# A change to a kernel

A Trainium2 kernel in Tile for eight cores. Each change is traced through the code before it is run; then its result is given, and at the end why.

## The inputs

From the reference program:

~~~python
D_MODEL = 2048
BATCH = 1
SEQ = 256
DEPTH = 1
GRID_W = 64
CTX_LEN = 256
MIX_W = D_MODEL
GDN_W = MIX_W // 2
HYENA_W = MIX_W - GDN_W
GDN_HEADS = 8
GDN_HEAD_DIM = GDN_W // GDN_HEADS
GDN_CONV = 5
GDN_CHUNK = 64
HYENA_CONV = 3
HYENA_EMB = 33
HYENA_FILTER_W = 64
HYENA_DECAY_TARGET = 1e-2
HYENA_FAST_PCT = 0.3
HYENA_SLOW_PCT = 1.5
D_FF = ((8 * D_MODEL // 3 + 255) // 256) * 256
EPS = 1e-6
COL_K = 0
COL_V = COL_K + GDN_W
COL_Q = COL_V + GDN_W
COL_BETA = COL_Q + GDN_W
COL_Z = COL_BETA + 4 * GDN_HEADS
COL_HY = COL_Z + GDN_W
IN_COLS = COL_HY + 3 * HYENA_W
kernel_name = "hybrid_gdn_hyena_prefix_dit_block"
~~~

The reference program's inputs, by name, type and shape, before any split over the cores:

~~~text
x: bfloat16 [1, 256, 2048]
c: bfloat16 [1, 2048]
ctx: bfloat16 [1, 256, 2048]
c_ctx: bfloat16 [2048]
w_mod: bfloat16 [1, 2048, 12288]
b_mod: bfloat16 [1, 12288]
norm_pre_mix: bfloat16 [1, 2048]
norm_post_mix: bfloat16 [1, 2048]
norm_pre_ffn: bfloat16 [1, 2048]
norm_post_ffn: bfloat16 [1, 2048]
w_in: bfloat16 [1, 2048, 7200]
conv_qkv: bfloat16 [1, 5, 3072]
a_log: bfloat16 [1, 2, 8]
dt_bias: bfloat16 [1, 2, 8]
gdn_norm: bfloat16 [1, 128]
conv_hy: bfloat16 [1, 3, 3072]
conv_hy_b: bfloat16 [1, 3072]
filt_w1: bfloat16 [1, 33, 64]
filt_b1: bfloat16 [1, 64]
filt_freq1: bfloat16 [1, 64]
filt_w2: bfloat16 [1, 64, 64]
filt_b2: bfloat16 [1, 64]
filt_freq2: bfloat16 [1, 64]
filt_w3: bfloat16 [1, 64, 64]
filt_b3: bfloat16 [1, 64]
filt_freq3: bfloat16 [1, 64]
filt_w4: bfloat16 [1, 64, 2048]
hyena_bias: bfloat16 [1, 1024]
w_out: bfloat16 [1, 2048, 2048]
w_gate: bfloat16 [1, 2048, 5632]
w_up: bfloat16 [1, 2048, 5632]
w_down: bfloat16 [1, 5632, 2048]
~~~

## The kernel

This version passes the check below. Parts that the changes do not touch are left out, as marked.

~~~python
import math
import numpy as np
import concourse.bass as bass
import concourse.tile as tile
from concourse import mybir
_ALL = ("core_a", "core_b", "hbm")
_GROUPS = [list(range(8))]
BF = mybir.dt.bfloat16
F32 = mybir.dt.float32
ACT = mybir.ActivationFunctionType
OP = mybir.AluOpType
AX = mybir.AxisListType
EPS = 1e-6
BIG = 1e30
def input_shard_spec():
    return {
        "w_gate": (None, None, _ALL),
        "w_up": (None, None, _ALL),
        "w_down": (None, _ALL, None),
        "w_out": (None, None, _ALL),
        "a_log": (None, None, _ALL),
        "dt_bias": (None, None, _ALL),
        "filt_b1": (None, None),
    }
def _consts():
# ... lines 26 to 28 left out
    same = (blk[:, None] == blk[None, :]).astype(np.float32)
    le = (i[:, None] <= i[None, :]).astype(np.float32)
    ge = (i[:, None] >= i[None, :]).astype(np.float32)
    half = np.zeros((2, 128, 128), np.float32)
# ... lines 33 to 41 left out
    ident = np.eye(128, dtype=np.float32)
    ka = np.concatenate(
        [ident, same * le, same * ge, same, half[0], half[1]] + tric + big_e + big_t + [idc] + lvl,
        axis=1).astype(ml_dtypes.bfloat16)
    t = np.arange(256)
    ang = 2 * np.pi / 512.0 * np.outer(t + 0.5, t + 0.5)
    cm = np.cos(ang).astype(np.float32).reshape(2, 128, 256).transpose(1, 0, 2).reshape(128, 512)
    sm = np.sin(ang).astype(np.float32).reshape(2, 128, 256).transpose(1, 0, 2).reshape(128, 512)
    kd = np.concatenate([cm, sm], axis=1).astype(ml_dtypes.bfloat16)
    L = 256
# ... lines 52 to 56 left out
    zt = np.ascontiguousarray(z.T)
# ... lines 58 to 60 left out
    win = np.exp(-t01[:, None] * deltas).astype(np.float32)
# ... lines 62 to 70 left out
    return ka, kd, cols, zt, win, np.eye(8, dtype=np.float32)
def kernel(tc, ins, outs):
    nc = tc.nc
    PE, V, A, G, SP = nc.tensor, nc.vector, nc.scalar, nc.gpsimd, nc.sync
    cka, ckd, ccols, czt, cdel, ceye8 = _consts()
    d_ka = nc.inline_tensor(cka, name="c_ka")
    d_kd = nc.inline_tensor(ckd, name="c_kd")
    d_co = nc.inline_tensor(ccols, name="c_co")
    d_zt = nc.inline_tensor(czt, name="c_zt")
# ... lines 80 to 82 left out
    pid = SP.partition_id()
    pid_a = A.partition_id()
    pid_g = G.partition_id()
    DEP = mybir.DependencyInfo(mybir.DependencyClass.Sync, mybir.DependencyReason.DATA)
    def after(inst, dep):
        tc.add_manual_dep(inst.ins, dep.ins.name, DEP, reason="pace")
    from contextlib import ExitStack
    st = ExitStack()
    with st:
        st.enter_context(tc.manual_schedule(engines={mybir.EngineType.PE}))
        cp = st.enter_context(tc.sbuf_pool(name="cp", bufs=1))
        wk = st.enter_context(tc.sbuf_pool(name="wk", bufs=2))
        pp = st.enter_context(tc.psum_pool(name="pp", bufs=8))
        def S(shape, dt=BF, name=None, tag=None, bufs=None):
            return cp.tile(shape, dt, name=name, tag=tag or name, bufs=bufs)
        def P(shape, dt=F32, name="ps"):
            return pp.tile(shape, dt, name=name, tag="ps", bufs=5)
        def P2(shape, dt=F32, name="ps2"):
            return pp.tile(shape, dt, name=name, tag="pj", bufs=3)
        def flat(ap):
            return ap.rearrange("p a b -> p (a b)")
        cc = S([128, 2, 16], name="cc")
        SP.dma_start(out=cc[:, 0, :], in_=ins["c"][0, :].rearrange("(p k) -> p k", k=16))
        SP.dma_start(out=cc[:, 1, :], in_=ins["c_ctx"][:].rearrange("(p k) -> p k", k=16))
        ka = S([128, cka.shape[1]], BF, name="ka")
        A.dma_start(out=ka[:, 0:128], in_=d_ka[:, 0:128])
        rows = S([16, 128], BF, name="rows")
        rowb = S([29, 128], BF, name="rowb")
        for t in range(2):
            A.dma_start(out=rows[6 * t:6 * t + 6, :],
                        in_=ins["b_mod"][0].rearrange("(s c) -> s c", s=6)[:, bass.ds(pid_a * 256 + 128 * t, 128)])
        A.dma_start(out=rows[12:14, :], in_=ins["norm_pre_mix"][0, bass.ds(pid_a * 256, 256)].rearrange("(a b) -> a b", a=2))
        A.dma_start(out=rows[14:16, :], in_=ins["norm_pre_ffn"][0, bass.ds(pid_a * 256, 256)].rearrange("(a b) -> a b", a=2))
        wmod = ins["w_mod"][0].rearrange("(p k) c -> p k c", k=16)
        big = []
        def bigload(out_, in_, depth=3):
            d = SP.dma_start(out=out_, in_=in_)
            if len(big) >= depth:
                after(d, big[-depth])
            big.append(d)
            return d
        wm = []
        def load_wm(j):
            w = S([128, 16, 256], name="wm%d" % j, tag="wm8", bufs=3)
            for k in range(2):
                bigload(w[:, 8 * k:8 * k + 8, :], wmod[:, 8 * k:8 * k + 8, bass.ds(pid * 256 + 2048 * j, 256)])
            wm.append(w)
        load_wm(0)
        load_wm(1)
        win = ins["w_in"][0].rearrange("(k p) c -> p k c", p=128)
        wb = S([128, 16, 32], name="wb")
        bigload(wb[:], win[:, :, 3072:3104])
        ct = S([128, 2, 2048], name="ct")
        xt = S([128, 2, 2048], name="xt")
        for m in range(2):
            bigload(ct[:, m, :], ins["ctx"][0, m * 128:(m + 1) * 128, :])
        bigload(ka[:, 128:], d_ka[:, 128:])
        ident = ka[:, 0:128]
        b_trif, b_trib, b_same = ka[:, 128:256], ka[:, 256:384], ka[:, 384:512]
        b_tric = ka[:, 768:896].rearrange("p (d c) -> p d c", d=2)
        big_e = ka[:, 896:1024].rearrange("p (d c) -> p d c", d=2)
        big_t = ka[:, 1024:1152].rearrange("p (d c) -> p d c", d=2)
        idc = ka[:, 1152:1216]
        lvl = ka[:, 1216:1600].rearrange("p (l c) -> p l c", l=6)
        for j in range(3):
            A.dma_start(out=rowb[5 * j:5 * j + 5, :], in_=ins["conv_qkv"][0, :, bass.ds(pid_a * 128 + 1024 * j, 128)])
        for j in range(3):
            A.dma_start(out=rowb[15 + 3 * j:18 + 3 * j, :], in_=ins["conv_hy"][0, :, bass.ds(pid_a * 128 + 1024 * j, 128)])
        A.dma_start(out=rowb[24:27, :], in_=ins["conv_hy_b"][0].rearrange("(j c) -> j c", j=3)[:, bass.ds(pid_a * 128, 128)])
        A.dma_start(out=rowb[27:28, :], in_=ins["hyena_bias"][0:1, bass.ds(pid_a * 128, 128)])
        A.dma_start(out=rowb[28:29, :], in_=ins["gdn_norm"][0:1, :])
        frt = S([6, 64], BF, name="frt")
        for j, nme in enumerate(("filt_b1", "filt_freq1", "filt_b2", "filt_freq2", "filt_b3", "filt_freq3")):
            G.dma_start(out=frt[j:j + 1, :], in_=ins[nme][0:1, :])
        zt = S([33, 256], F32, name="zt")
        fw1 = S([33, 64], BF, name="fw1")
        fw2 = S([64, 64], BF, name="fw2")
        fw3 = S([64, 64], BF, name="fw3")
        fw4 = S([64, 2, 128], BF, name="fw4")
        G.dma_start(out=zt[:], in_=d_zt[:, :])
        G.dma_start(out=fw1[:], in_=ins["filt_w1"][0])
        G.dma_start(out=fw2[:], in_=ins["filt_w2"][0])
        G.dma_start(out=fw3[:], in_=ins["filt_w3"][0])
        fw1f = S([33, 64], F32, name="fw1f")
        fw2f = S([64, 64], F32, name="fw2f")
        fw3f = S([64, 64], F32, name="fw3f")
        fw4f = S([64, 256], F32, name="fw4f")
        G.tensor_copy(fw1f[:], fw1[:])
        G.tensor_copy(fw2f[:], fw2[:])
        G.tensor_copy(fw3f[:], fw3[:])
        mhalf = S([128, 8], F32, name="mhalf")
        epst = S([128, 1], F32, name="epst")
        G.memset(mhalf[:], -0.5)
        G.memset(epst[:], EPS)
        G.dma_start(out=fw4[:], in_=ins["filt_w4"][0].rearrange("k (j c) -> k j c", j=2)[:, :, bass.ds(pid_g * 128, 128)])
        onehot = S([128, 8], F32, name="onehot")
        G.dma_start(out=onehot[:], in_=d_eye[bass.ds(pid_g, 1), :].partition_broadcast(128))
        gal = S([128, 2, 2], BF, name="gal")
        G.dma_start(out=gal[:, 0, :], in_=ins["a_log"][:, :, 0].partition_broadcast(128))
        G.dma_start(out=gal[:, 1, :], in_=ins["dt_bias"][:, :, 0].partition_broadcast(128))
        co = S([128, 6], F32, name="co")
        G.dma_start(out=co[:], in_=d_co[:, :])
        fwin = S([128, 2, 128], F32, name="fwin")
        G.dma_start(out=fwin[:], in_=d_del.rearrange("(m p) c -> p m c", p=128)[:, :, bass.ds(pid_g * 128, 128)])
        G.tensor_copy(fw4f[:], flat(fw4[:]))
        cosw, sinw, nsinw = [[co[:, 2 * j:2 * j + 1], co[:, 2 * j + 1:2 * j + 2]] for j in range(3)]
        csl = S([128, 16, 2], BF, name="csl")
        A.activation(csl[:].rearrange("p k v -> p v k"), cc[:], ACT.Silu)
        kf = S([128, 768], F32, name="kf")
        G.tensor_copy(kf[:, 0:640], ka[:, 128:768])
        trif, trib, same = kf[:, 0:128], kf[:, 128:256], kf[:, 256:384]
        half = [kf[:, 384:512], kf[:, 512:640]]
        fps = P([64, 6], BF, "fps")
        PE.transpose(fps[:], frt[:], ident[0:6, 0:6])
        fcol = S([64, 6], F32, name="fcol")
        V.tensor_copy(fcol[:], fps[:])
        fcur = [zt]
        lsins = []
        def flayer(li):
            w = (fw1f, fw2f, fw3f)[li]
            cur = fcur[-1]
            fp = P([64, 256], F32, "fp")
            PE.matmul(fp[:], w[:], cur[:], start=True, stop=True)
            arg = wk.tile([64, 256], F32, name="farg", bufs=1)
            V.tensor_scalar(arg[:], fp[:], fcol[:, 2 * li:2 * li + 1], fcol[:, 2 * li + 1:2 * li + 2], OP.add, OP.mult)
            V.tensor_scalar(arg[:], arg[:], 1.0 / (2 * math.pi), None, OP.mult)
            rnd = wk.tile([64, 256], F32, name="frnd", bufs=1)
            V.tensor_scalar(rnd[:], arg[:], 12582912.0, -12582912.0, OP.add, OP.add)
            V.tensor_tensor(arg[:], arg[:], rnd[:], OP.subtract)
            V.tensor_scalar(arg[:], arg[:], 0.4999999, -0.4999999, OP.min, OP.max)
            nxt = S([64, 256], F32, name="fh%d" % li)
            lsins.append(A.activation(nxt[:], arg[:], ACT.Sin, scale=2 * math.pi))
            fcur.append(nxt)
        flayer(0)
        rps = P([128, 16], BF, "rps")
        PE.transpose(rps[:], rows[:], ident[0:16, 0:16])
        rm = S([128, 16], F32, name="rm")
        V.tensor_copy(rm[:], rps[:])
        def rsqrt(dst, src, mul, add, n):
            V.tensor_scalar(dst, src, mul, add, OP.mult, OP.add)
            return G.tensor_tensor(dst, dst, mhalf[:, 0:n], OP.pow)
        mps = P([128, 4, 2], F32, "mps")
        for t in range(4):
            for k in range(16):
                PE.matmul(mps[:, t, :], wm[t // 2][:, k, (t % 2) * 128:(t % 2 + 1) * 128], csl[:, k, :], start=(k == 0), stop=(k == 15))
        flayer(1)
        modm = S([128, 2, 4], F32, name="modm")
        for t in range(2):
            V.tensor_scalar(modm[:, t, 2:4], mps[:, t, :], rm[:, 6 * t:6 * t + 1], None, OP.add)
            V.tensor_scalar(modm[:, t, 0:2], mps[:, 2 + t, :], rm[:, 6 * t + 1:6 * t + 2], 1.0, OP.add, OP.add)
            lastm = V.tensor_scalar(modm[:, t, 0:2], modm[:, t, 0:2], rm[:, 12 + t:13 + t], None, OP.mult)
        modall = S([128, 8, 8], F32, name="modall")
        def gather(dst, src):
            with tc.collective(replica_groups=_GROUPS, shared_outs=[dst], sems=1) as c_:
                (recv,) = c_.sems
                inc = c_.remote_dma_broadcast_einops(dst, src, remote_sem=recv, repeat="R p f -> S p R f")
                c_.wait_inc(recv, inc, acquire=[dst])
                return c_.last_trigger
        gather(modall[:], flat(modm[:]))
        flayer(2)
        rqs = P([128, 29], BF, "rqs")
        PE.transpose(rqs[:], rowb[:], ident[0:29, 0:29])
        rc = S([128, 29], F32, name="rc")
        V.tensor_copy(rc[:], rqs[:])
        win = ins["w_in"][0].rearrange("(k p) c -> p k c", p=128)
        for m in range(2):
            d = bigload(xt[:, m, :], ins["x"][0, m * 128:(m + 1) * 128, :])
            if m == 0:
                after(d, lastm)
        wcol = {}
        wq = S([128, 7, 16, 128], name="wq", tag="WQ")
        for nme, base in (("k", 0), ("v", 1024), ("q", 2048), ("vh", 4128 + 2048), ("x1", 4128 + 1024), ("x0", 4128), ("z", 3104)):
            w = wq[:, len(wcol)]
            bigload(w, win[:, :, bass.ds(pid * 128 + base, 128)])
            wcol[nme] = w
            if nme == "k":
                kd = S([128, ckd.shape[1]], BF, name="kd")
                A.dma_start(out=kd[:], in_=d_kd[:, :])
                cm = kd[:, 0:512].rearrange("p (a f) -> p a f", a=2)
                sm = kd[:, 512:1024].rearrange("p (a f) -> p a f", a=2)
        rbc = S([128, 4, 256], BF, name="rbc")
        G.dma_start(out=rbc[:, 0:2, :], in_=ins["b_mod"][0:1].rearrange("o (s c) -> o s c", s=6)[:, 2:6:3, bass.ds(pid_g * 256, 256)].partition_broadcast(128))
        G.dma_start(out=rbc[:, 2, :], in_=ins["norm_post_mix"][0:1, bass.ds(pid_g * 256, 256)].partition_broadcast(128))
        G.dma_start(out=rbc[:, 3, :], in_=ins["norm_post_ffn"][0:1, bass.ds(pid_g * 256, 256)].partition_broadcast(128))
        hT = S([128, 16, 512], name="hT")
        rr = S([128, 4], F32, name="rr")
        ssq = S([128, 4], F32, name="ssq")
        pows = []
        def layernorm(si, src):
            for m in range(2):
                i = 2 * si + m
                if m == 0:
                    junk = hT[:, 0:8, 256 * si:256 * si + 256]
                    A.activation(junk, src[:, m, :].rearrange("p (a b) -> p a b", b=256), ACT.Square, accum_out=ssq[:, i:i + 1])
                else:
                    junk = hT[:, 8:16, 256 * si:256 * si + 256]
                    sv = src[:, m, :].rearrange("p (a b) -> p a b", b=256)
                    V.scalar_tensor_tensor(junk, sv, 1.0, sv, OP.mult, OP.mult, accum_out=ssq[:, i:i + 1])
            i = 2 * si
            pows.append(rsqrt(rr[:, i:i + 2], ssq[:, i:i + 2], 1.0 / 2048, EPS, 2))
            dr = []
            for m in range(2):
                d_ = wk.tile([128, 128], BF, name="drr", bufs=4)
                V.tensor_scalar(d_[:], ident, rr[:, i + m:i + m + 1], None, OP.mult)
                dr.append(d_)
            vi = 1 - si
            for k2 in range(8):
                tp = P([128, 2, 256], F32, "tp")
                for kk_ in range(2):
                    k = 2 * k2 + kk_
                    for m in range(2):
                        PE.matmul(tp[:, kk_, m * 128:(m + 1) * 128], src[:, m, k * 128:(k + 1) * 128], dr[m][:], start=True, stop=True)
                for kk_ in range(2):
                    sl = slice(4 * kk_ + vi, 4 * kk_ + vi + 1)
                    sl2 = slice(4 * kk_ + 2 + vi, 4 * kk_ + 3 + vi)
                    dst = hT[:, 2 * k2 + kk_, 256 * si:256 * si + 256]
                    if kk_ == 0:
                        A.activation(dst, tp[:, kk_, :], ACT.Identity, scale=modall[:, k2, sl], bias=modall[:, k2, sl2])
                    else:
                        V.tensor_scalar(dst, tp[:, kk_, :], modall[:, k2, sl], modall[:, k2, sl2], OP.mult, OP.add)
                yield
        ones_b = S([128, 128], BF, name="ones_b")
# ... lines 305 to 326 left out
        G.memset(ATb[:], 0.0)
        def hs(h):
            return slice(64 * h, 64 * h + 64)
        idb = idc.unsqueeze(1).to_broadcast([128, 4, 64])
        def lvm(l):
            return lvl[:, l, :].unsqueeze(1).to_broadcast([128, 4, 64])
        def prod(L, Rr):
            o = P([128, 4, 64], F32, "np")
            for sy in range(4):
                for h in range(2):
                    PE.matmul(o[hs(h), sy, :], L[hs(h), sy, :], Rr[hs(h), sy, :], start=True, stop=True)
            return o
        res = {}
        def proj(nme, si, pad, key):
            pj = P2([128, 256], F32, "pj")
            for k in range(16):
                PE.matmul(pj[:], wcol[nme][:, k, :], hT[:, k, 256 * si:256 * si + 256], start=(k == 0), stop=(k == 15))
                if k in (3, 7, 11):
                    yield
            if pad is None:
                res[key] = pj
            else:
                pb = wk.tile([128, 256 + 2 * pad], BF, name="pb%d" % pad, bufs=3)
                G.memset(pb[:, 0:pad], 0.0)
                G.memset(pb[:, 256 + pad:256 + 2 * pad], 0.0)
                A.copy(pb[:, pad:pad + 256], pj[:])
                res[key] = pb
            yield
        def conv(pb, d0, n):
            cv = P2([128, 256], F32, "cv")
            for i in range(n):
                PE.matmul(cv[:], dg[:, d0 + i, :], pb[:, i:i + 256], start=(i == 0), stop=(i == n - 1))
            return cv
        def silu(dst, src):
            xc = wk.tile([128, 256], F32, name="sil_x")
            sg_ = wk.tile([128, 256], F32, name="sil_s")
            V.tensor_scalar(xc[:], src, -40.0, None, OP.max)
            A.activation(sg_[:], xc[:], ACT.Exp, scale=-1.0)
            A.activation(sg_[:], sg_[:], ACT.Ln, bias=1.0)
            A.activation(sg_[:], sg_[:], ACT.Exp, scale=-1.0)
            V.tensor_tensor(dst, xc[:], sg_[:], OP.mult)
        def unit(dst, raw, scale, bias):
            sq = wk.tile([128, 256], BF, name="un_q")
            V.tensor_tensor(sq[:], raw, raw, OP.mult)
            yield
            sp = P([128, 256], F32, "un_p")
            PE.matmul(sp[:], ones_b[:], sq[:], start=True, stop=True)
            rs = wk.tile([128, 256], F32, name="un_r")
            A.activation(rs[:], sp[:], ACT.Ln, scale=scale, bias=bias)
            A.activation(rs[:], rs[:], ACT.Exp, scale=-0.5)
            V.tensor_tensor(dst, raw, rs[:], OP.mult)
            yield
# ... lines 379 to 383 left out
        def stream(s):
# ... lines 385 to 416 left out
            kraw = wk.tile([128, 256], BF, name="kraw")
            silu(kraw[:], ck[:])
            dif = S([128, 2, 2, 64], F32, name="dif%d" % s)
            E = S([128, 2, 2, 64], BF, name="E%d" % s)
            V.tensor_tensor(dif[:], rp[:], g["gc"][:].unsqueeze(3).to_broadcast([128, 2, 2, 64]), OP.subtract)
            dm = wk.tile([128, 2, 2, 64], F32, name="dm", tag="un_r")
# ... lines 423 to 439 left out
            if s == 1:
                ET = g["ET"] = S([128, 2, 2, 64], BF, name="ET")
                dm = wk.tile([128, 2, 2, 64], F32, name="dm", tag="un_r")
# ... lines 443 to 448 left out
            vraw = wk.tile([128, 256], BF, name="vraw")
# ... lines 450 to 456 left out
            X = S([128, 4, 64], BF, name="X%d" % s)
            V.tensor_tensor(X[:].rearrange("p (d m) c -> p d m c", d=2), kk[:].unsqueeze(1).to_broadcast([128, 2, 2, 64]), E[:], OP.mult)
            T = wk.tile([128, 4, 64], BF, name="T%d" % s)
# ... lines 460 to 466 left out
            XT = S([128, 4, 64], BF, name="XT%d" % s)
            A.copy(XT[:], xp[:])
            TT = wk.tile([128, 4, 64], BF, name="TT%d" % s)
            V.tensor_tensor(TT[:], XT[:], lvm(0), OP.mult)
            V.tensor_tensor(TT[:], TT[:], idb, OP.add)
            XM = S([128, 4, 4, 64], BF, name="XM%d" % s)
# ... lines 473 to 476 left out
            for lv in range(1, 6):
                Z = wk.tile([128, 4, 64], BF, name="Z%d" % s)
# ... lines 479 to 496 left out
                if lv < 5:
                    o2 = prod(TT, Z)
                    Tn = wk.tile([128, 4, 64], BF, name="T%d" % s)
                    V.tensor_tensor(Tn[:], o2[:], T[:], OP.add)
                    o3 = prod(Z, TT)
                    TTn = wk.tile([128, 4, 64], BF, name="TT%d" % s)
                    V.tensor_tensor(TTn[:], o3[:], TT[:], OP.add)
                    TT, T = TTn, Tn
# ... lines 505 to 545 left out
            for n in range(4):
                for d in range(2):
# ... lines 548 to 551 left out
                    if n < steps:
                        ps = sps[h][:, n // 2, d, :]
                        Sn = wk.tile([128, 128], BF, name="Sn%d" % d, bufs=3)
# ... lines 555 to 563 left out
        def queries():
            yield from proj("q", 1, 2, "q")
            cq = conv(res["q"], 10, 5)
            qraw = wk.tile([128, 256], BF, name="kraw")
# ... lines 568 to 577 left out
            for m in range(2):
                for h in range(2):
                    c0 = m * 128 + h * 64
                    PE.matmul(kq[hs(h), m, :], kT[1][:, c0:c0 + 64], qTn[:, c0:c0 + 64], start=True, stop=True)
            for h in range(2):
                V.tensor_tensor(ATb[hs(h), :, 64 * h:64 * h + 64].rearrange("p (d m) c -> p d m c", d=2),
                                kq[hs(h)].unsqueeze(1).to_broadcast([64, 2, 2, 64]), gt[1]["ET"][hs(h)], OP.mult)
            tq = P([128, 2, 128], BF, "tq")
            for m in range(2):
                PE.transpose(tq[:, m, :], qTn[:, m * 128:(m + 1) * 128], ident)
            yield
            qd = S([128, 2, 2, 128], BF, name="qd")
# ... lines 590 to 594 left out
            for d in range(2):
                for m in range(2):
                    PE.transpose(tqd[:, d * 2 + m, :], qd[:, d, m, :], ident)
            qT = res["qT"] = S([128, 6, 128], BF, name="qT")
            A.copy(qT[:, 2:6, :], tqd[:])
            yield
        pm = S([128, 2, 2, 128], BF, name="pm")
        for m in range(2):
            fp = P([128, 2, 128], F32, "fp4")
            PE.matmul(flat(fp[:]), fcur[-1][:, m * 128:(m + 1) * 128], fw4f[:], start=True, stop=True)
            fb = wk.tile([128, 2, 128], F32, name="ffb", tag="farg", bufs=1)
            V.tensor_tensor(fb[:], fp[:], fwin[:, m, :].unsqueeze(1).to_broadcast([128, 2, 128]), OP.mult)
            if m == 0:
                V.memset(fb[0:1, 1, :], 0.0)
            G.tensor_tensor(pm[:, m, 0, :], fb[:, 0, :], fb[:, 1, :], OP.add)
            G.tensor_tensor(pm[:, m, 1, :], fb[:, 1, :], fb[:, 0, :], OP.subtract)
        Kr = S([128, 2, 128], F32, name="Kr")
        Ki = S([128, 2, 128], F32, name="Ki")
        for f in range(2):
            tC = P([128, 2, 128], F32, "tC")
            tS = P([128, 2, 128], F32, "tS")
            for m in range(2):
                PE.matmul(flat(tC[:]), cm[:, m, f * 128:(f + 1) * 128], flat(pm[:, m]), start=(m == 0), stop=(m == 1))
            for m in range(2):
                PE.matmul(flat(tS[:]), sm[:, m, f * 128:(f + 1) * 128], flat(pm[:, m]), start=(m == 0), stop=(m == 1))
            V.tensor_scalar(Kr[:, f, :], tC[:, 0, :], cosw[f], None, OP.mult)
            V.scalar_tensor_tensor(Kr[:, f, :], tS[:, 0, :], sinw[f], Kr[:, f, :], OP.mult, OP.add)
            V.tensor_scalar(Ki[:, f, :], tS[:, 1, :], cosw[f], None, OP.mult)
            V.scalar_tensor_tensor(Ki[:, f, :], tC[:, 1, :], nsinw[f], Ki[:, f, :], OP.mult, OP.add)
        def hyena():
            yield from proj("vh", 1, 1, "vh")
            yield from proj("x1", 1, 1, "x1")
            vcp = conv(res["vh"], 21, 3)
            x1c = conv(res["x1"], 18, 3)
            x1s = S([128, 256], F32, name="x1s", tag="fh2")
            A.activation(x1s[:], x1c[:], ACT.Identity, bias=rc[:, 25:26])
            uh = S([128, 256], BF, name="uh")
            V.scalar_tensor_tensor(uh[:], vcp[:], rc[:, 26:27], x1s[:], OP.add, OP.mult)
            yield
            yield from proj("x0", 1, 1, "x0")
            up = P([128, 2, 128], BF, "up")
            for m in range(2):
                PE.transpose(up[:, m, :], uh[:, m * 128:(m + 1) * 128], ident)
            ut = S([128, 2, 128], BF, name="ut")
            A.copy(ut[:], up[:])
            yield
            x0c = conv(res["x0"], 15, 3)
            x0s = S([128, 256], F32, name="x0s", tag="pm")
            A.activation(x0s[:], x0c[:], ACT.Identity, bias=rc[:, 24:25])
            yield
            uc = P2([128, 2, 128], F32, "uc")
            us = P2([128, 2, 128], F32, "us")
            for dst, mat in ((uc, cm), (us, sm)):
                for f in range(2):
                    for m in range(2):
                        PE.matmul(dst[:, f, :], mat[:, m, f * 128:(f + 1) * 128], ut[:, m, :], start=(m == 0), stop=(m == 1))
                yield
            t1 = S([128, 2, 128], F32, name="t1", tag="fh0")
            t2 = S([128, 2, 128], F32, name="t2", tag="fh1")
            Yr = S([128, 2, 128], BF, name="Yr")
            Yn = S([128, 2, 128], BF, name="Yn")
            V.tensor_tensor(t1[:], uc[:], Kr[:], OP.mult)
            V.tensor_tensor(t2[:], us[:], Ki[:], OP.mult)
            G.tensor_tensor(Yr[:], t1[:], t2[:], OP.add)
            t3 = S([128, 2, 128], F32, name="t3", tag="zt")
            t4 = S([128, 2, 128], F32, name="t4", tag="fw4f")
            V.tensor_tensor(t3[:], us[:], Kr[:], OP.mult)
            V.tensor_tensor(t4[:], uc[:], Ki[:], OP.mult)
            G.tensor_tensor(Yn[:], t3[:], t4[:], OP.subtract)
            yield
            yield from proj("z", 1, None, "z")
            zs = res["zs"] = S([128, 256], BF, name="zs")
            silu(zs[:], res["z"][:])
            yp = P2([128, 256], F32, "yp")
            for f in range(2):
                PE.matmul(yp[:], Yr[:, f, :], cm[:, f, :], start=(f == 0), stop=False)
            for f in range(2):
                PE.matmul(yp[:], Yn[:, f, :], sm[:, f, :], start=False, stop=(f == 1))
            yt = S([128, 256], F32, name="yt", tag="wbm")
            V.scalar_tensor_tensor(yt[:], uh[:], rc[:, 27:28], yp[:], OP.mult, OP.add)
            ym = S([128, 256], BF, name="ym")
            V.tensor_tensor(ym[:], yt[:], x0s[:], OP.mult)
            yall = res["yall"] = S([128, 8, 256], BF, name="yall")
            gather(yall[:], ym[:])
            yield
        def run(gen, n=1):
            for _ in range(n):
                try:
                    next(gen)
                except StopIteration:
                    return False
            return True
# ... lines 687 to 698 left out
        C, X_, Q, H = stream(0), stream(1), queries(), hyena()
# ... lines 700 to 712 left out
        for k in range(2):
            bigload(w5[:, 8 * k:8 * k + 8, :], wmod[:, 8 * k:8 * k + 8, bass.ds(pid * 256 + 2048 * 5, 256)])
        wm.append(w5)
        wout = S([128, 16, 256], name="wout", tag="ct")
        wosrc = ins["w_out"][0].rearrange("(k p) c -> p k c", p=128)
        for k in (1, 0):
            bigload(wout[:, 8 * k:8 * k + 8, :], wosrc[:, 8 * k:8 * k + 8, :])
        xres = S([128, 2, 256], name="xres")
        bigload(xres[:], ins["x"][0].rearrange("(m p) c -> p m c", p=128)[:, :, bass.ds(pid * 256, 256)])
        wg = S([128, 16, 640], name="wg")
        wu = S([128, 16, 768], name="wu", tag="WQ")
        gsrc = ins["w_gate"][0].rearrange("(k p) c -> p k c", p=128)
        usrc = ins["w_up"][0].rearrange("(k p) c -> p k c", p=128)
        for k4 in range(4):
            ks = slice(4 * k4, 4 * k4 + 4)
            bigload(wg[:, ks, :], gsrc[:, ks, 64:704])
        bigload(wu[:, :, 0:64], gsrc[:, :, 0:64])
        for k4 in range(4):
            ks = slice(4 * k4, 4 * k4 + 4)
            bigload(wu[:, ks, 64:768], usrc[:, ks, :])
        wdh = S([128, 4, 2048], name="wdh", tag="hT")
        dsrc = ins["w_down"][0]
        wd = [wdh[:, j] for j in range(4)]
        for j in range(4):
            bigload(wd[j], dsrc[64 + 128 * j:192 + 128 * j, :])
        wdx = S([128, 2, 2048], name="wdx", tag="wm8", bufs=3)
        wd += [wdx[:, 0], wdx[:, 1]]
        bigload(wd[4], dsrc[64 + 512:192 + 512, :])
        bigload(wd[5][0:64], dsrc[0:64, :])
        oss = S([128, 2], F32, name="oss")
        orr = S([128, 2], F32, name="orr")
        for m in range(2):
            oj = wk.tile([128, 128], BF, name="oj")
            A.activation(oj[:], pos[:, m, :], ACT.Square, accum_out=oss[:, m:m + 1])
        rsqrt(orr[:], oss[:], 1.0 / 128, EPS, 2)
        op_ = P([128, 256], BF, "op_")
        for m in range(2):
            on = wk.tile([128, 128], BF, name="on")
            V.tensor_scalar(on[:], pos[:, m, :], orr[:, m:m + 1], None, OP.mult)
            PE.transpose(op_[:, m * 128:(m + 1) * 128], on[:], ident)
        om = S([128, 256], BF, name="om")
        V.scalar_tensor_tensor(om[:], op_[:], rc[:, 28:29], zs[:], OP.mult, OP.mult)
        oall = S([128, 8, 256], BF, name="oall", tag="dg")
        gather(oall[:], om[:])
        grow = S([128, 2, 256], F32, name="grow", tag="nG1")
        def gmod(i):
            gp = P2([128, 256], F32, "gp")
            for k in range(16):
                PE.matmul(gp[:], csl[:, k, 0:1].to_broadcast([128, 128]), wm[2 + 3 * i][:, k, :], start=(k == 0), stop=(k == 15))
            V.tensor_tensor(grow[:, i, :], gp[:], rbc[:, i, :], OP.add)
            G.tensor_tensor(grow[:, i, :], grow[:, i, :], rbc[:, 2 + i, :], OP.mult)
        gmod(0)
        fps2 = P2([128, 4], F32, "fps2")
# ... lines 766 to 775 left out
        for m in range(2):
            j0 = wk.tile([128, 256], F32, name="j1", tag="sil_x")
# ... lines 778 to 784 left out
        for m in range(2):
            pw = pws[0][:, m, :]
            j1 = wk.tile([128, 256], F32, name="j1", tag="sil_x")
            A.activation(j1[:], pw, ACT.Square, accum_out=st3[:, m, 0:1])
            V.tensor_tensor(u[:, m, :], pw, grow[:, 0, :], OP.mult)
            j2 = wk.tile([128, 256], F32, name="frnd", bufs=1)
            V.scalar_tensor_tensor(j2[:], u[:, m, :], 1.0, xres[:, m, :], OP.mult, OP.mult, accum_out=st3[:, m, 1:2])
            j3 = wk.tile([128, 256], F32, name="j1", tag="sil_x")
# ... lines 793 to 799 left out
        r2 = S([128, 2], F32, name="r2")
        rsqrt(r1[:], sums[:, :, 0], 1.0 / 2048, EPS, 2)
        q1 = S([128, 2], F32, name="q1")
        V.tensor_tensor(q1[:], r1[:], sums[:, :, 2], OP.mult)
        V.scalar_tensor_tensor(q1[:], sums[:, :, 1], 2.0, q1[:], OP.mult, OP.add)
        V.tensor_tensor(q1[:], q1[:], r1[:], OP.mult)
        V.tensor_tensor(q1[:], q1[:], sums[:, :, 3], OP.add)
        rsqrt(r2[:], q1[:], 1.0 / 2048, EPS, 2)
        sres = S([128, 2, 256], F32, name="sres", tag="XM1")
        hpre = S([128, 2, 256], BF, name="hpre", tag="KB0")
# ... lines 810 to 813 left out
        for t in range(2):
            for m in range(2):
                PE.transpose(hp[:, t, m * 128:(m + 1) * 128], hpre[:, m, t * 128:(t + 1) * 128], ident)
        h2 = S([128, 2, 256], BF, name="h2", tag="KB1")
        for t in range(2):
            V.tensor_scalar(h2[:, t, :], hp[:, t, :], fmod[:, 2 * t + 1:2 * t + 2], fmod[:, 2 * t:2 * t + 1], OP.mult, OP.add)
        h2all = S([128, 8, 512], BF, name="h2all", tag="wm8", bufs=3)
        gather(h2all[:], h2[:].rearrange("p a b -> p (a b)"))
        ff = S([128, 6, 256], BF, name="ff", tag="kf")
        for j in range(6):
            pg = P2([128, 2, 256], F32, "pg")
            for i in range(2 if j < 5 else 1):
                for k in range(16):
                    if j == 5:
                        w = wu[:, k, 0:128]
                    elif i == 0:
                        w = wg[:, k, 128 * j:128 * j + 128]
                    else:
                        w = wu[:, k, 128 + 128 * j:256 + 128 * j]
                    PE.matmul(pg[:, i, :], w, h2all[:, k // 2, (k % 2) * 256:(k % 2) * 256 + 256], start=(k == 0), stop=(k == 15))
            sg = wk.tile([128, 256], BF, name="sg")
            if j < 5:
                A.activation(sg[:], pg[:, 0, :], ACT.Silu)
                V.tensor_tensor(ff[:, j, :], pg[:, 1, :], sg[:], OP.mult)
            else:
                A.activation(sg[0:64, :], pg[0:64, 0, :], ACT.Silu)
                V.tensor_tensor(ff[0:64, j, :], pg[64:128, 0, :], sg[0:64, :], OP.mult)
# ... lines 841 to 847 left out
        om_ = S([128, 2, 256], BF, name="outm", tag="UW0")
        oa = S([128, 2, 8, 256], BF, name="oa", tag="wm8", bufs=3)
        def down(m, nb):
            pdp = P2([128, 512], F32, "pdp")
            for j in range(6):
                M = 128 if j < 5 else 64
                PE.matmul(pdp[:], ff[0:M, j, m * 128:(m + 1) * 128], wd[j][0:M, nb * 512:(nb + 1) * 512], start=(j == 0), stop=(j == 5))
            dst = flat(pdA[:, m, 2 * nb:2 * nb + 2, :])
            if nb % 2 == 0:
                A.copy(dst, pdp[:])
            else:
                V.tensor_copy(dst, pdp[:])
        def exchange(m):
            rd = rdA[m]
            with tc.collective(replica_groups=_GROUPS, shared_outs=[rd[:]], sems=1) as c_:
                (recv,) = c_.sems
                inc = c_.remote_dma_broadcast_einops(rd[:], pdA[:, m], remote_sem=recv, rearrange="R p S f -> S p R f")
                c_.wait_inc(recv, inc, acquire=[rd[:]])
        def total(m):
            ps_ = P([128, 256], F32, "fs")
            for r in range(8):
                PE.matmul(ps_[:], ident, rdA[m][:, r, :], start=(r == 0), stop=(r == 7))
            j4 = wk.tile([128, 256], F32, name="j1", tag="sil_x")
            A.activation(j4[:], ps_[:], ACT.Square, accum_out=fst[:, m:m + 1])
            V.tensor_tensor(vf[:, m, :], ps_[:], grow[:, 1, :], OP.mult)
            gather(fall[:, m, :].unsqueeze(2), fst[:, m:m + 1])
        def finish(m):
            V.tensor_reduce(fsum[:, m:m + 1], fall[:, m, :], AX.X, OP.add)
            rsqrt(r3[:, m:m + 1], fsum[:, m:m + 1], 1.0 / 2048, EPS, 1)
            V.scalar_tensor_tensor(om_[:, m, :], vf[:, m, :], r3[:, m:m + 1], sres[:, m, :], OP.mult, OP.add)
            gather(oa[:, m], om_[:, m, :])
            (SP, A)[m].dma_start(out=out[0, m * 128:(m + 1) * 128, :].rearrange("p (r c) -> p r c", r=8), in_=oa[:, m])
# ... lines 880 to 892 left out
~~~

## The check

Each version is built for the chip and then run in the instruction-level simulator with its race detector on. The run must end, and the outputs must be finite and agree with the reference within bounds. A version can fail by a data race, a semaphore race, a deadlock, NaN or inf, wrong values, a read of memory that it has not written, or a refusal by the build. The simulator fills memory that was never written with NaN and refuses most reads of bytes that still belong to an earlier tile. Tile gives a tile its slot at its first write; tiles of one tag take their slots in the order in which the code first writes them, while other ready work may be reordered; a deadlock over slots is found when the kernel is built.

## Change 1, to the kernel above

~~~diff
--- before.py
+++ after.py
@@ -106,6 +106,12 @@
         SP.dma_start(out=cc[:, 1, :], in_=ins["c_ctx"][:].rearrange("(p k) -> p k", k=16))
         ka = S([128, cka.shape[1]], BF, name="ka")
         A.dma_start(out=ka[:, 0:128], in_=d_ka[:, 0:128])
+        zt = S([33, 256], F32, name="zt")
+        fw1 = S([33, 64], BF, name="fw1")
+        fw2 = S([64, 64], BF, name="fw2")
+        fw3 = S([64, 64], BF, name="fw3")
+        A.dma_start(out=zt[:], in_=d_zt[:, :])
+        A.dma_start(out=fw1[:], in_=ins["filt_w1"][0])
         rows = S([16, 128], BF, name="rows")
         rowb = S([29, 128], BF, name="rowb")
         for t in range(2):
@@ -136,7 +142,6 @@
         xt = S([128, 2, 2048], name="xt")
         for m in range(2):
             bigload(ct[:, m, :], ins["ctx"][0, m * 128:(m + 1) * 128, :])
-        bigload(ka[:, 128:], d_ka[:, 128:])
         ident = ka[:, 0:128]
         b_trif, b_trib, b_same = ka[:, 128:256], ka[:, 256:384], ka[:, 384:512]
         b_tric = ka[:, 768:896].rearrange("p (d c) -> p d c", d=2)
@@ -154,22 +159,16 @@
         frt = S([6, 64], BF, name="frt")
         for j, nme in enumerate(("filt_b1", "filt_freq1", "filt_b2", "filt_freq2", "filt_b3", "filt_freq3")):
             G.dma_start(out=frt[j:j + 1, :], in_=ins[nme][0:1, :])
-        zt = S([33, 256], F32, name="zt")
-        fw1 = S([33, 64], BF, name="fw1")
-        fw2 = S([64, 64], BF, name="fw2")
-        fw3 = S([64, 64], BF, name="fw3")
         fw4 = S([64, 2, 128], BF, name="fw4")
-        G.dma_start(out=zt[:], in_=d_zt[:, :])
-        G.dma_start(out=fw1[:], in_=ins["filt_w1"][0])
         G.dma_start(out=fw2[:], in_=ins["filt_w2"][0])
         G.dma_start(out=fw3[:], in_=ins["filt_w3"][0])
         fw1f = S([33, 64], F32, name="fw1f")
         fw2f = S([64, 64], F32, name="fw2f")
         fw3f = S([64, 64], F32, name="fw3f")
         fw4f = S([64, 256], F32, name="fw4f")
-        G.tensor_copy(fw1f[:], fw1[:])
-        G.tensor_copy(fw2f[:], fw2[:])
-        G.tensor_copy(fw3f[:], fw3[:])
+        V.tensor_copy(fw1f[:], fw1[:])
+        V.tensor_copy(fw2f[:], fw2[:])
+        V.tensor_copy(fw3f[:], fw3[:])
         mhalf = S([128, 8], F32, name="mhalf")
         epst = S([128, 1], F32, name="epst")
         G.memset(mhalf[:], -0.5)
@@ -214,6 +213,7 @@
             lsins.append(A.activation(nxt[:], arg[:], ACT.Sin, scale=2 * math.pi))
             fcur.append(nxt)
         flayer(0)
+        flayer(1)
         rps = P([128, 16], BF, "rps")
         PE.transpose(rps[:], rows[:], ident[0:16, 0:16])
         rm = S([128, 16], F32, name="rm")
@@ -221,11 +221,11 @@
         def rsqrt(dst, src, mul, add, n):
             V.tensor_scalar(dst, src, mul, add, OP.mult, OP.add)
             return G.tensor_tensor(dst, dst, mhalf[:, 0:n], OP.pow)
+        flayer(2)
         mps = P([128, 4, 2], F32, "mps")
         for t in range(4):
             for k in range(16):
                 PE.matmul(mps[:, t, :], wm[t // 2][:, k, (t % 2) * 128:(t % 2 + 1) * 128], csl[:, k, :], start=(k == 0), stop=(k == 15))
-        flayer(1)
         modm = S([128, 2, 4], F32, name="modm")
         for t in range(2):
             V.tensor_scalar(modm[:, t, 2:4], mps[:, t, :], rm[:, 6 * t:6 * t + 1], None, OP.add)
@@ -238,8 +238,7 @@
                 inc = c_.remote_dma_broadcast_einops(dst, src, remote_sem=recv, repeat="R p f -> S p R f")
                 c_.wait_inc(recv, inc, acquire=[dst])
                 return c_.last_trigger
-        gather(modall[:], flat(modm[:]))
-        flayer(2)
+        tr_mod = gather(modall[:], flat(modm[:]))
         rqs = P([128, 29], BF, "rqs")
         PE.transpose(rqs[:], rowb[:], ident[0:29, 0:29])
         rc = S([128, 29], F32, name="rc")
@@ -248,42 +247,41 @@
         for m in range(2):
             d = bigload(xt[:, m, :], ins["x"][0, m * 128:(m + 1) * 128, :])
             if m == 0:
-                after(d, lastm)
+                after(d, tr_mod)
+        bigload(ka[:, 128:], d_ka[:, 128:])
         wcol = {}
-        wq = S([128, 7, 16, 128], name="wq", tag="WQ")
         for nme, base in (("k", 0), ("v", 1024), ("q", 2048), ("vh", 4128 + 2048), ("x1", 4128 + 1024), ("x0", 4128), ("z", 3104)):
-            w = wq[:, len(wcol)]
-            bigload(w, win[:, :, bass.ds(pid * 128 + base, 128)])
+            w = S([128, 16, 128], name="w_" + nme, tag="W%d" % len(wcol))
+            bigload(w[:], win[:, :, bass.ds(pid * 128 + base, 128)])
             wcol[nme] = w
-            if nme == "k":
+            if nme == "q":
                 kd = S([128, ckd.shape[1]], BF, name="kd")
-                A.dma_start(out=kd[:], in_=d_kd[:, :])
+                bigload(kd[:], d_kd[:, :])
                 cm = kd[:, 0:512].rearrange("p (a f) -> p a f", a=2)
                 sm = kd[:, 512:1024].rearrange("p (a f) -> p a f", a=2)
         rbc = S([128, 4, 256], BF, name="rbc")
-        G.dma_start(out=rbc[:, 0:2, :], in_=ins["b_mod"][0:1].rearrange("o (s c) -> o s c", s=6)[:, 2:6:3, bass.ds(pid_g * 256, 256)].partition_broadcast(128))
-        G.dma_start(out=rbc[:, 2, :], in_=ins["norm_post_mix"][0:1, bass.ds(pid_g * 256, 256)].partition_broadcast(128))
-        G.dma_start(out=rbc[:, 3, :], in_=ins["norm_post_ffn"][0:1, bass.ds(pid_g * 256, 256)].partition_broadcast(128))
+        SP.dma_start(out=rbc[:, 0:2, :], in_=ins["b_mod"][0:1].rearrange("o (s c) -> o s c", s=6)[:, 2:6:3, bass.ds(pid * 256, 256)].partition_broadcast(128))
+        SP.dma_start(out=rbc[:, 2, :], in_=ins["norm_post_mix"][0:1, bass.ds(pid * 256, 256)].partition_broadcast(128))
+        SP.dma_start(out=rbc[:, 3, :], in_=ins["norm_post_ffn"][0:1, bass.ds(pid * 256, 256)].partition_broadcast(128))
         hT = S([128, 16, 512], name="hT")
         rr = S([128, 4], F32, name="rr")
-        ssq = S([128, 4], F32, name="ssq")
+        ssq = S([128, 2, 4], F32, name="ssq")
         pows = []
         def layernorm(si, src):
             for m in range(2):
                 i = 2 * si + m
-                if m == 0:
-                    junk = hT[:, 0:8, 256 * si:256 * si + 256]
-                    A.activation(junk, src[:, m, :].rearrange("p (a b) -> p a b", b=256), ACT.Square, accum_out=ssq[:, i:i + 1])
-                else:
-                    junk = hT[:, 8:16, 256 * si:256 * si + 256]
-                    sv = src[:, m, :].rearrange("p (a b) -> p a b", b=256)
-                    V.scalar_tensor_tensor(junk, sv, 1.0, sv, OP.mult, OP.mult, accum_out=ssq[:, i:i + 1])
+                sv = src[:, m, :].rearrange("p (a b) -> p a b", b=256)
+                A.activation(hT[:, 8 * m:8 * m + 4, 256 * si:256 * si + 256], sv[:, 0:4], ACT.Square, accum_out=ssq[:, 0, i:i + 1])
+                V.scalar_tensor_tensor(hT[:, 8 * m + 4:8 * m + 8, 256 * si:256 * si + 256], sv[:, 4:8], 1.0, sv[:, 4:8], OP.mult, OP.mult, accum_out=ssq[:, 1, i:i + 1])
             i = 2 * si
-            pows.append(rsqrt(rr[:, i:i + 2], ssq[:, i:i + 2], 1.0 / 2048, EPS, 2))
+            with tc.high_priority():
+                V.tensor_tensor(ssq[:, 0, i:i + 2], ssq[:, 0, i:i + 2], ssq[:, 1, i:i + 2], OP.add)
+                pows.append(rsqrt(rr[:, i:i + 2], ssq[:, 0, i:i + 2], 1.0 / 2048, EPS, 2))
             dr = []
             for m in range(2):
                 d_ = wk.tile([128, 128], BF, name="drr", bufs=4)
-                V.tensor_scalar(d_[:], ident, rr[:, i + m:i + m + 1], None, OP.mult)
+                with tc.high_priority():
+                    V.tensor_scalar(d_[:], ident, rr[:, i + m:i + m + 1], None, OP.mult)
                 dr.append(d_)
             vi = 1 - si
             for k2 in range(8):
@@ -598,29 +596,32 @@
             qT = res["qT"] = S([128, 6, 128], BF, name="qT")
             A.copy(qT[:, 2:6, :], tqd[:])
             yield
-        pm = S([128, 2, 2, 128], BF, name="pm")
-        for m in range(2):
-            fp = P([128, 2, 128], F32, "fp4")
-            PE.matmul(flat(fp[:]), fcur[-1][:, m * 128:(m + 1) * 128], fw4f[:], start=True, stop=True)
-            fb = wk.tile([128, 2, 128], F32, name="ffb", tag="farg", bufs=1)
-            V.tensor_tensor(fb[:], fp[:], fwin[:, m, :].unsqueeze(1).to_broadcast([128, 2, 128]), OP.mult)
-            if m == 0:
-                V.memset(fb[0:1, 1, :], 0.0)
-            G.tensor_tensor(pm[:, m, 0, :], fb[:, 0, :], fb[:, 1, :], OP.add)
-            G.tensor_tensor(pm[:, m, 1, :], fb[:, 1, :], fb[:, 0, :], OP.subtract)
         Kr = S([128, 2, 128], F32, name="Kr")
         Ki = S([128, 2, 128], F32, name="Ki")
-        for f in range(2):
-            tC = P([128, 2, 128], F32, "tC")
-            tS = P([128, 2, 128], F32, "tS")
-            for m in range(2):
-                PE.matmul(flat(tC[:]), cm[:, m, f * 128:(f + 1) * 128], flat(pm[:, m]), start=(m == 0), stop=(m == 1))
-            for m in range(2):
-                PE.matmul(flat(tS[:]), sm[:, m, f * 128:(f + 1) * 128], flat(pm[:, m]), start=(m == 0), stop=(m == 1))
-            V.tensor_scalar(Kr[:, f, :], tC[:, 0, :], cosw[f], None, OP.mult)
-            V.scalar_tensor_tensor(Kr[:, f, :], tS[:, 0, :], sinw[f], Kr[:, f, :], OP.mult, OP.add)
-            V.tensor_scalar(Ki[:, f, :], tS[:, 1, :], cosw[f], None, OP.mult)
-            V.scalar_tensor_tensor(Ki[:, f, :], tC[:, 1, :], nsinw[f], Ki[:, f, :], OP.mult, OP.add)
+        def taps():
+            pm = S([128, 2, 2, 128], BF, name="pm")
+            for m in range(2):
+                fp = P([128, 2, 128], F32, "fp4")
+                PE.matmul(flat(fp[:]), fcur[-1][:, m * 128:(m + 1) * 128], fw4f[:], start=True, stop=True)
+                fb = wk.tile([128, 2, 128], F32, name="ffb", tag="farg", bufs=1)
+                V.tensor_tensor(fb[:], fp[:], fwin[:, m, :].unsqueeze(1).to_broadcast([128, 2, 128]), OP.mult)
+                if m == 0:
+                    V.memset(fb[0:1, 1, :], 0.0)
+                G.tensor_tensor(pm[:, m, 0, :], fb[:, 0, :], fb[:, 1, :], OP.add)
+                G.tensor_tensor(pm[:, m, 1, :], fb[:, 1, :], fb[:, 0, :], OP.subtract)
+            yield
+            for f in range(2):
+                tC = P([128, 2, 128], F32, "tC")
+                tS = P([128, 2, 128], F32, "tS")
+                for m in range(2):
+                    PE.matmul(flat(tC[:]), cm[:, m, f * 128:(f + 1) * 128], flat(pm[:, m]), start=(m == 0), stop=(m == 1))
+                for m in range(2):
+                    PE.matmul(flat(tS[:]), sm[:, m, f * 128:(f + 1) * 128], flat(pm[:, m]), start=(m == 0), stop=(m == 1))
+                V.tensor_scalar(Kr[:, f, :], tC[:, 0, :], cosw[f], None, OP.mult)
+                V.scalar_tensor_tensor(Kr[:, f, :], tS[:, 0, :], sinw[f], Kr[:, f, :], OP.mult, OP.add)
+                V.tensor_scalar(Ki[:, f, :], tS[:, 1, :], cosw[f], None, OP.mult)
+                V.scalar_tensor_tensor(Ki[:, f, :], tC[:, 1, :], nsinw[f], Ki[:, f, :], OP.mult, OP.add)
+                yield
         def hyena():
             yield from proj("vh", 1, 1, "vh")
             yield from proj("x1", 1, 1, "x1")
@@ -632,6 +633,7 @@
             V.scalar_tensor_tensor(uh[:], vcp[:], rc[:, 26:27], x1s[:], OP.add, OP.mult)
             yield
             yield from proj("x0", 1, 1, "x0")
+            yield from taps()
             up = P([128, 2, 128], BF, "up")
             for m in range(2):
                 PE.transpose(up[:, m, :], uh[:, m * 128:(m + 1) * 128], ident)
@@ -639,7 +641,7 @@
             A.copy(ut[:], up[:])
             yield
             x0c = conv(res["x0"], 15, 3)
-            x0s = S([128, 256], F32, name="x0s", tag="pm")
+            x0s = S([128, 256], F32, name="x0s")
             A.activation(x0s[:], x0c[:], ACT.Identity, bias=rc[:, 24:25])
             yield
             uc = P2([128, 2, 128], F32, "uc")
@@ -720,25 +722,18 @@
         xres = S([128, 2, 256], name="xres")
         bigload(xres[:], ins["x"][0].rearrange("(m p) c -> p m c", p=128)[:, :, bass.ds(pid * 256, 256)])
         wg = S([128, 16, 640], name="wg")
-        wu = S([128, 16, 768], name="wu", tag="WQ")
+        wus = [S([128, 3, 640], name="wu%d" % i, tag="W%d" % i) for i in range(6)]
+        wgu = S([128, 16, 128], name="wgu", tag="W6")
         gsrc = ins["w_gate"][0].rearrange("(k p) c -> p k c", p=128)
         usrc = ins["w_up"][0].rearrange("(k p) c -> p k c", p=128)
         for k4 in range(4):
             ks = slice(4 * k4, 4 * k4 + 4)
             bigload(wg[:, ks, :], gsrc[:, ks, 64:704])
-        bigload(wu[:, :, 0:64], gsrc[:, :, 0:64])
-        for k4 in range(4):
-            ks = slice(4 * k4, 4 * k4 + 4)
-            bigload(wu[:, ks, 64:768], usrc[:, ks, :])
-        wdh = S([128, 4, 2048], name="wdh", tag="hT")
-        dsrc = ins["w_down"][0]
-        wd = [wdh[:, j] for j in range(4)]
-        for j in range(4):
-            bigload(wd[j], dsrc[64 + 128 * j:192 + 128 * j, :])
-        wdx = S([128, 2, 2048], name="wdx", tag="wm8", bufs=3)
-        wd += [wdx[:, 0], wdx[:, 1]]
-        bigload(wd[4], dsrc[64 + 512:192 + 512, :])
-        bigload(wd[5][0:64], dsrc[0:64, :])
+        for i in range(6):
+            n = 3 if i < 5 else 1
+            bigload(wus[i][:, 0:n, :], usrc[:, 3 * i:3 * i + n, 64:704])
+        bigload(wgu[:, :, 0:64], gsrc[:, :, 0:64])
+        bigload(wgu[:, :, 64:128], usrc[:, :, 0:64])
         oss = S([128, 2], F32, name="oss")
         orr = S([128, 2], F32, name="orr")
         for m in range(2):
@@ -818,18 +813,29 @@
         for t in range(2):
             V.tensor_scalar(h2[:, t, :], hp[:, t, :], fmod[:, 2 * t + 1:2 * t + 2], fmod[:, 2 * t:2 * t + 1], OP.mult, OP.add)
         h2all = S([128, 8, 512], BF, name="h2all", tag="wm8", bufs=3)
-        gather(h2all[:], h2[:].rearrange("p a b -> p (a b)"))
+        tr_h2 = gather(h2all[:], flat(h2[:]))
+        wdh = S([128, 4, 2048], name="wdh", tag="hT")
+        dsrc = ins["w_down"][0]
+        wd = [wdh[:, j] for j in range(4)]
+        for j in range(4):
+            d = bigload(wd[j], dsrc[64 + 128 * j:192 + 128 * j, :])
+            if j == 0:
+                after(d, tr_h2)
+        wdx = S([128, 2, 2048], name="wdx", tag="wm8", bufs=3)
+        wd += [wdx[:, 0], wdx[:, 1]]
+        bigload(wd[4], dsrc[64 + 512:192 + 512, :])
+        bigload(wd[5][0:64], dsrc[0:64, :])
         ff = S([128, 6, 256], BF, name="ff", tag="kf")
         for j in range(6):
             pg = P2([128, 2, 256], F32, "pg")
             for i in range(2 if j < 5 else 1):
                 for k in range(16):
                     if j == 5:
-                        w = wu[:, k, 0:128]
+                        w = wgu[:, k, :]
                     elif i == 0:
                         w = wg[:, k, 128 * j:128 * j + 128]
                     else:
-                        w = wu[:, k, 128 + 128 * j:256 + 128 * j]
+                        w = wus[k // 3][:, k % 3, 128 * j:128 * j + 128]
                     PE.matmul(pg[:, i, :], w, h2all[:, k // 2, (k % 2) * 256:(k % 2) * 256 + 256], start=(k == 0), stop=(k == 15))
             sg = wk.tile([128, 256], BF, name="sg")
             if j < 5:
~~~

### Trace

1. Hunks in order.
 - a: `zt`, `fw1` and their loads move from G to A, and the tiles `fw2`, `fw3` move up.
 - b: `bigload(ka[:, 128:], d_ka[:, 128:])` leaves its place after the `ct` loads.
 - c: the casts to `fw1f`, `fw2f`, `fw3f` move from G to V.
 - d: `flayer(1)` and `flayer(2)` move ahead of the `mps` matmuls.
 - e: `gather` for `modall` returns `tr_mod`, which paces the first `xt` load; the `ka[:, 128:]` load reappears after the `xt` loads.
 - f: `wq` (tag WQ) becomes seven tiles, tags W0..W6; `kd` joins the bigload chain after "q".
 - g: the `rbc` loads move to SP; `ssq` becomes [128, 2, 4]; each square is split between A and V.
 - h: the `pm`, `Kr`, `Ki` computation becomes `taps()`, called within `hyena`; `x0s` leaves tag "pm".
 - i: `wu` becomes `wus[0..5]` (W0..W5) and `wgu` (W6).
 - j: `wdh`, `wdx` loads move behind the `h2all` gather.

2. Hunk a. `zt` is written by `A.dma_start(out=zt[:], ...)` and `fw1` likewise, both before `V.tensor_copy(fw1f[:], fw1[:])` and the first `PE.matmul(fp[:], w[:], cur[:], ...)`. `fw2` and `fw3` are still loaded by G before their casts. Closed by those lines. The V casts are SBUF to SBUF from BF to F32, which the engine allows.

3. Hunks b and e, `ka`. The tile is [128, 1600] or wider; columns 0:128 are written near the top by `A.dma_start(out=ka[:, 0:128], ...)`. Columns 128 and up have a single writer, the bigload. Who reads them between the old place and the new one?
 - The slices `b_trif` .. `lvl` are views and read nothing by themselves.
 - `fps`, `rps` and `rqs` use `ident[0:6, 0:6]`, `ident[0:16, 0:16]` and `ident[0:29, 0:29]`, all inside 0:128 and already written.
 - `G.tensor_copy(kf[:, 0:640], ka[:, 128:768])` stands after the `csl` activation and before `fps`, and no hunk moves it. It reads 640 columns per partition, all at or above 128.

4. Is that copy really traced before the load? The order after the change is: `ka[:, 0:128]` load; `csl`; the `kf` copy; `flayer(0)`, `flayer(1)`, `flayer(2)`; the `mps` matmuls; `modm`; `tr_mod = gather(...)`; `rqs`; two `xt` loads; then `bigload(ka[:, 128:], d_ka[:, 128:])`. Dependencies come from the history of accesses as the code is traced. At the copy there is no earlier write of columns 128:768, so it gets no wait for one. The later load is a write after a read: it waits for the copy, so reordering cannot bring the load ahead. The load is also behind the `xt` loads in the depth-3 chain, the first of which waits for `tr_mod`. On every schedule the copy reads bytes that nobody has written in this tile. `kf` supplies `trif`, `trib`, `same` and `half`, so the values are not junk by design. This is a certain failure of a read of unwritten memory.

5. Hunk d. `flayer(2)` uses `fw3f` and `fcol[:, 4:6]`, both written above. The `farg` and `frnd` tags have one buffer each and are reused in order: layer 0, 1, 2. PE keeps code order, and each layer's matmul waits for the previous Sin. P tiles: `fps`, `fp`, `rps`, `mps` pass through 5 slots, each freed by a V or A read. It holds.

6. Hunk f. W tags: `[128, 16, 128]` BF is 4096 bytes per partition; seven give 28672, equal to the old 7*16*128*2. `wcol[nme][:, k, :]` still indexes [128, 128]. `kd` is loaded in the chain before `taps` and the `uc`/`us` matmuls read `cm` and `sm`. `x0s` adds 1024 bytes on its own tag; the total cannot be formed from the printed lines.

7. Hunk g. For si = 0, m = 0: A writes `hT[:, 0:4]` and `ssq[:, 0, 0:1]`, V writes `hT[:, 4:8]` and `ssq[:, 1, 0:1]`; m = 1 uses 8:12 and 12:16, column 1. For si = 1 the columns are 2 and 3. The sum reads `ssq[:, 0, i:i + 2]` and `ssq[:, 1, i:i + 2]`, four values all written. The halves `sv[:, 0:4]` and `sv[:, 4:8]` cover all 2048 elements.

8. Hunk h. `x1s` has tag "fh2" with one buffer, and `fh2` is `fcur[-1]`, read in `taps` by `PE.matmul(flat(fp[:]), fcur[-1][:, ...], fw4f[:], ...)`. In `hyena`, `x1s` is written before `taps` is called. Does this cycle? The write of `x1s` waits until both `fp4` matmuls have read `fh2`. On PE, `proj("x0")` stands before them, and `up`, which needs `uh` and so `x1s`, stands behind them. Thus PE can reach `taps` without `x1s`.

9. That wait does hold two of the three "pj" slots: `x1c` until `x1s` is written, `vcp` until `uh`. The `pj` of "x0" needs the third. If another generator had an unfinished `pj` open at that point, with its remaining matmuls later on PE, PE would block and the slots would form a cycle. The driver that interleaves C, X_, Q and H is in the lines left out, so this stays possible and unproved. `t1` (fh0) and `t2` (fh1), `t3` (zt) and `t4` (fw4f) are written after `taps` and raise nothing.

10. Hunk i. For k = 0: `wus[0][:, 0]`; k = 7: `wus[2][:, 1]`; k = 15: `wus[5][:, 0]`, the only row loaded there (n = 1). Columns 64:704 give 640, and 128*4 + 128 = 640. `wgu` holds gate 0:64 and up 0:64, as `wu[:, k, 0:128]` did. Agreed with the old layout. The tiles are 3840 and 4096 bytes against 4096-byte slots.

11. Hunk j. `wdh` and `wdx` are loaded before `down` reads `wd`. `wdx` now follows `h2all` in tag wm8; the loads wait on `tr_h2`, and nothing that leads to that trigger reads `wd`. Row range 64 of `wd[5]` matches M = 64.

12. Ranking. The slot cycle of step 9 would be found earlier, at build time, but depends on unseen lines. The `kf` copy is certain on the printed lines and comes early in the run, before any NaN could reach an output. The forecast is a failure by a read of never-written memory at `G.tensor_copy(kf[:, 0:640], ka[:, 128:768])`.

Verdict before the run: it reads memory that it has not written, or goes out of bounds (chance of passing: 3 in 100).

### Result

The version read memory that it had not written, or went out of bounds.

~~~text
concourse.bass_interp.WorkerFailure: Worker process crashed during simulation: 1 (exit code 1), 2 (exit code 1), 3 (exit code 1), 4 (exit code 1), 5 (exit code 1), 7 (exit code 1), 8 (exit code 1)
Worker 1 raised RuntimeError: Attempt to read data for sbuf tensor ka_114 (id: 7) accessed memory that's uninitialized
(The other workers' errors are in this exception's `raised`, and on stderr.)
~~~

## Trying a fix

Steps 3 and 4 found this: `ka_114` is the tile `ka`, and its unwritten columns 128:768 are read by the `kf` copy. The hunk that moved `bigload(ka[:, 128:], ...)` set it off. The copy must follow that load; moving it keeps the load behind `xt`.

~~~diff
--- before.py
+++ after.py
@@ -189,5 +189,4 @@
         A.activation(csl[:].rearrange("p k v -> p v k"), cc[:], ACT.Silu)
         kf = S([128, 768], F32, name="kf")
-        G.tensor_copy(kf[:, 0:640], ka[:, 128:768])
         trif, trib, same = kf[:, 0:128], kf[:, 128:256], kf[:, 256:384]
         half = [kf[:, 384:512], kf[:, 512:640]]
@@ -250,4 +249,5 @@
                 after(d, tr_mod)
         bigload(ka[:, 128:], d_ka[:, 128:])
+        G.tensor_copy(kf[:, 0:640], ka[:, 128:768])
         wcol = {}
         for nme, base in (("k", 0), ("v", 1024), ("q", 2048), ("vh", 4128 + 2048), ("x1", 4128 + 1024), ("x0", 4128), ("z", 3104)):
~~~

The copy now has a traced write of its source to wait for, and no printed line reads `kf` before it. No tile is added, so space is unchanged. The slots were accepted by the build of the failing version, which weighs against the cycle of step 9, though the moved copy can alter the schedule. A left-out early reader of `kf`, or a fault later in the run, remains possible. Chance of passing: 84 in 100.

The patched version passed the check.

The run confirms that ordering the copy behind the load removes the failure; the patched version was not run on a chip. It cures the fault: the copy now waits for the data it needs, with no order beyond that. It gives up only the early fill of `kf`, and no part of the change. Putting the load back ahead of the copy would also mend it, but would undo that move. The other hunks passed together; no run tested one alone.

## Why change 1 failed

Tile derives dependencies from the accesses in traced order: a read waits for the writes traced before it and for no write traced after it, and a write traced later waits for the read. Before the change the load of `ka[:, 128:]` was traced ahead of the copy, so the copy was a read after a write and waited for the data.

A chip would be harmed: by the code's own order `trif`, `trib`, `same` and `half` would hold whatever lay in SBUF. That was not run.

The trace in hindsight. Steps 3 and 4 decided it. Two asides overstate the pacing, without bearing on the verdict. `bigload` makes a load wait only for the third load before it. In step 4 the chain therefore ties the `ka` load to the second `ct` load, not to the `xt` loads. In step 11 only the first `wd` load is given a wait for `tr_h2`, and the fourth gets it through the chain. Step 9 rested on left-out lines and stayed open; the results settle it: both versions were built and reached the simulator, so no slot cycle was found, and the patched version keeps the same `taps()` placement and tags. Step 6 left the space total open; the build accepted that too.

To carry over. When a load is moved later in a Tile kernel, list every read of the bytes it writes, column range by column range, and check that each read that needs the loaded data is still traced after it; a read traced first gets no wait for that load.
